# A change to a kernel

A Trainium2 kernel in raw Bass for eight cores. Each change is traced through the code before it is run; then its result is given, and at the end why.

## The inputs

From the reference program:

~~~python
D_MODEL = 1024
BATCH = 8
SEQ = 2048
DEPTH = 1
DEC_BATCH = 128
DEC_SEQ = 8
PAST_LEN = 16384
CONV_W = 4
LRU_WIDTH = D_MODEL
LRU_BLOCKS = 8
LRU_BLOCK = LRU_WIDTH // LRU_BLOCKS
LRU_C = 8.0
GDN_HEADS = 8
GDN_DK = 128
GDN_DV = 128
GDN_KEY_W = GDN_HEADS * GDN_DK
GDN_VAL_W = GDN_HEADS * GDN_DV
GDN_QKV_W = 2 * GDN_KEY_W + GDN_VAL_W
GDN_CHUNK = 64
NORM_EPS = 1e-6
IN_SPLITS = (LRU_WIDTH, LRU_WIDTH, GDN_QKV_W, GDN_VAL_W, GDN_HEADS, GDN_HEADS, D_MODEL, D_MODEL)
IN_WIDTH = sum(IN_SPLITS)
def setup_inputs(seed: int = 0) -> dict:
    key = jax.random.key(seed)
    ks = jax.random.split(key, 24)
    f32 = jnp.float32
    nrm = lambda k, shape, s: jax.random.normal(k, shape, f32) * s
    a_u = jax.random.uniform(ks[14], (DEPTH, LRU_WIDTH), f32, 0.9, 0.999)
    dt = jnp.exp(jax.random.uniform(ks[17], (DEPTH, GDN_HEADS), f32, np.log(0.001), np.log(0.1)))
    return {
        "x_prompt": nrm(ks[0], (BATCH, SEQ, D_MODEL), 1.0),
        "x_sample": nrm(ks[1], (DEC_BATCH, DEC_SEQ, D_MODEL), 1.0),
        "state_lru_conv": nrm(ks[2], (DEPTH, DEC_BATCH, CONV_W - 1, LRU_WIDTH), 1.0),
        "state_lru_h": nrm(ks[3], (DEPTH, DEC_BATCH, LRU_WIDTH), 0.5),
        "state_gdn_conv": nrm(ks[4], (DEPTH, DEC_BATCH, CONV_W - 1, GDN_QKV_W), 1.0),
        "state_gdn_S": nrm(ks[5], (DEPTH, DEC_BATCH, GDN_HEADS, GDN_DK, GDN_DV), 0.1),
        "norm_pre": 1.0 + nrm(ks[6], (DEPTH, D_MODEL), 0.05),
        "norm_post": 1.0 + nrm(ks[7], (DEPTH, D_MODEL), 0.05),
        "w_in": nrm(ks[8], (DEPTH, D_MODEL, IN_WIDTH), D_MODEL ** -0.5),
        "lru_conv_w": nrm(ks[9], (DEPTH, CONV_W, LRU_WIDTH), CONV_W ** -0.5),
        "lru_conv_b": nrm(ks[10], (DEPTH, LRU_WIDTH), 0.02),
        "lru_wa": nrm(ks[11], (DEPTH, LRU_BLOCKS, LRU_BLOCK, LRU_BLOCK), LRU_BLOCK ** -0.5),
        "lru_ba": nrm(ks[12], (DEPTH, LRU_WIDTH), 0.02),
        "lru_wx": nrm(ks[13], (DEPTH, LRU_BLOCKS, LRU_BLOCK, LRU_BLOCK), LRU_BLOCK ** -0.5),
        "lru_bx": nrm(ks[15], (DEPTH, LRU_WIDTH), 0.02),
        "lru_a_logit": jnp.log(a_u) - jnp.log1p(-a_u),
        "gdn_conv_w": nrm(ks[16], (DEPTH, CONV_W, GDN_QKV_W), CONV_W ** -0.5),
        "gdn_A_log": jnp.log(jax.random.uniform(ks[18], (DEPTH, GDN_HEADS), f32, 1.0, 16.0)),
        "gdn_dt_bias": dt + jnp.log(-jnp.expm1(-dt)),
        "gdn_norm_w": 1.0 + nrm(ks[19], (DEPTH, GDN_DV), 0.05),
        "w_br_lru": nrm(ks[20], (DEPTH, LRU_WIDTH, D_MODEL), LRU_WIDTH ** -0.5),
        "w_br_gdn": nrm(ks[21], (DEPTH, GDN_VAL_W, D_MODEL), GDN_VAL_W ** -0.5),
        "w_out": nrm(ks[22], (DEPTH, D_MODEL, D_MODEL), D_MODEL ** -0.5),
    }
~~~

## The kernel

This version passes the check below. Parts that the changes do not touch are left out, as marked.

~~~python
import numpy as np
import concourse.bass as bass
import concourse.mybir as mybir
from concourse.bass_utils import run_bass_kernel_spmd
from contextlib import ExitStack
F32 = mybir.dt.float32
BF16 = mybir.dt.bfloat16
F32R = mybir.dt.float32r
AF = mybir.ActivationFunctionType
ALU = mybir.AluOpType
NCORES = 8
D = 1024
KC = 8
NT = 17
TT = NT * 128
EPS = 1e-6
NV = 169
V_NPRE, V_LCW, V_LCB, V_LBA, V_LBX, V_LAL, V_GCW, V_GNW = 0, 8, 40, 48, 56, 64, 72, 168
SEGS = [(0, 512), (512, 1024), (1024, 1536), (1536, 2048), (2048, 2176)]
class Sig:
    def __init__(self, name, sem, base):
        self.name = name
        self.sem = sem
        self.base = base
        self.n = 0
    def up(self, ins, by=1):
        ins.then_inc(self.sem, by)
        self.n += by
        return self.n
class Eng:
    def __init__(self, e, seen):
        self.e = e
        self.seen = seen
    def wait_ge(self, sig, value):
        if value > self.seen.get(sig, 0):
            self.e.wait_ge(sig.sem, sig.base + value)
            self.seen[sig] = value
def levels(k):
    return 7 if k % 5 < 4 else 3
def gdn_order():
    when = []
    def put(t, *task):
        when.append((t, len(when), task))
    starts, burst = [], []
    tp = tc = th = 0.0
    ends = [(0.0, 0.0)] * 3
    for k in range(20):
# ... lines 48 to 52 left out
        tc = max(tc, tp + 36.0 * f, ends[-2][1] - (8.0 if k % 5 != 1 else 1.0))
        th = max(th, tc + 1.2 * (len(half) - 1) + 2.4 * (2 * levels(k) + 1 if full else 7))
        starts.append((tp, tc, th))
        tp += 36.0 * f
        tc = starts[-1][1] + 1.2 * (len(half) - 1) + 2.4 * (2 * levels(k) + 1 if full else 7)
        th += 36.0
        ends.append((tc, th))
    def next_burst(t):
        return min([b for b in burst if t < b < t + 14.0] + [t + 14.0]) if t < burst[-1] else t
    def post(t, last, k, x):
        put(t, "ors", k, x)
        t = max(t + 2.2, last + 0.6)
        put(t, "on", k, x)
        put(t + 1.8, "ont", k, x)
        put(t + 2.4, "go", k, x)
        return t + 1.8
    last = 0.0
    for k in range(20):
        s = k % 5
        full = s < 4
        f = 1.0 if full else 0.55
        tp, tc, th = starts[k]
        half = (0, 1) if full else (0,)
        gap, late = (4.3, 2.1) if full else (2.4, 1.2)
        for n, (hh, j) in enumerate(((0, 1), (1, 1), (0, 0), (1, 0), (0, 2), (1, 2))):
# ... lines 78 to 89 left out
        for hh in range(2):
# ... lines 91 to 110 left out
        for x in half:
# ... lines 112 to 124 left out
            for lv in range(2, levels(k) + 1):
# ... lines 126 to 128 left out
                    put(t + 0.6, "lb", k, x, lv)
                t += e
                if lv < levels(k) - 1:
                    put(t, "lx", k, x, lv)
                    put(t + 0.5, "lxe", k, x, lv)
                    t += e
            put(t, "uw", k, x)
            put(t + 0.5, "ub", k, x)
            put(t + 0.6, "wc", k, x)
        if full:
            for c in range(4):
                t = th + 9.0 * c
                x, cc = c // 2, c % 2
                if (s, c) == (0, 0):
                    put(t - 0.5, "s00", k)
                put(t, "cs", k, x, cc)
                put(t + 0.5, "cv", k, x, cc)
                put(t + 0.6, "qc", k, x, cc)
                put(t + 1.4, "co", k, x, cc)
                put(t + 1.9, "ce", k, x, cc)
                put(t + 2.7, "s16c", k, x, cc)
                if cc == 1:
                    put(t + 3.4, "os", k, x)
                    put(t + 6.0, "orr", k, x)
                    last = post(next_burst(t + 6.5) + 0.7, last, k, x)
        else:
            for hh in range(2):
                t = th + 20.0 * hh
                put(tc if hh == 0 else t - 7.0, "sq", k, hh)
                put(t, "s1", k, hh)
                put(t + 1.6, "s1c", k, hh)
                put(t + 2.2, "s2", k, hh)
                put(t + 2.8, "sv", k, hh)
                put(t + 3.3, "sc", k, hh)
                put(t + 3.4, "s3", k, hh)
                put(t + 3.9, "so", k, hh)
                for q4 in range(4):
                    put(t + 2.5 + 2.0 * q4, "km", k, hh, q4)
                    put(t + 4.6 + 2.0 * q4, "s4", k, hh, q4)
                    put(t + 5.2 + 2.0 * q4, "s5", k, hh, q4)
            t = th + 20.0 + 4.5
            put(t, "os", k, 0)
            put(t + 2.5, "orr", k, 0)
            last = post(next_burst(t + 3.0) + 0.7, last, k, 0)
    return [task for t, i, task in sorted(when)]
def lru_order():
    when = []
    def put(t, *task):
        when.append((t, len(when), task))
    at = [23.0 * (i // 5) + 5.2 * (i % 5) for i in range(42)]
    for i in range(40):
        g, s = i // 5, i % 5
        t, t1 = at[i], at[i + 1]
        put(t, "x", g, s)
        put(t - 1.0, "zi", g, s)
        put(t + 1.9, "za", g, s)
        put(t1 + 1.8, "cv", g, s)
        put(t + 2.8 if s < 4 else t + 1.0, "gt", g, s)
        put(t + 4.7 if s < 4 else t + 1.9, "sl", g, s)
        put(t + 5.4 if s < 4 else t + 2.5, "gm", g, s)
        put(t1 + 3.0, "xh", g, s)
        put(t1 + 3.7, "xf", g, s)
        put(t1 + 4.9, "ri", g, s)
        put(t1 + 5.5, "th", g, s)
        put(t1 + 6.9, "b1", g, s)
    for g in range(8):
        t = 23.0 * (g + 1)
        put(t - 6.0, "ea", g, 0)
# ... lines 197 to 208 left out
class K:
    def __init__(self):
        self.nc = bass.Bass("TRN2", target_bir_lowering=False)
        self.st = ExitStack()
        self.nsb = 0
        self.live, self.idle = [], []
        self.seen = {e: {} for e in ("pe", "act", "dve", "pool", "sp")}
    def sig(self, name):
        if self.idle:
            s = Sig(name, *self.idle.pop())
        else:
            s = Sig(name, self.st.enter_context(self.nc.semaphore(name)), 0)
        self.live.append(s)
        return s
    def dsig(self, name):
        return Sig(name, self.st.enter_context(self.nc.semaphore(name)), 0)
    def end_phase(self):
        self.idle += [(s.sem, s.base + s.n) for s in self.live]
        self.live = []
    def sb(self, ph, name, shape, dt=F32):
        self.nsb += 1
        return ph.enter_context(self.nc.sbuf_tensor("s%d_%s" % (self.nsb, name), shape, dt))
    def bank(self, i, a=0, b=512):
        return self.pst[i // 2][:, (i % 2) * 512 + a:(i % 2) * 512 + b]
    def bank16(self, i):
        return self.pst[i // 2][:, (i % 2) * 512:(i % 2) * 512 + 512].bitcast(BF16)
    def xsrc(self, i):
        return self.xp[i * 128:(i + 1) * 128, :] if i < 16 else self.xs
    def ydst(self, i):
        return self.yp[i * 128:(i + 1) * 128, :] if i < 16 else self.ys
    def build(self):
        nc, st = self.nc, self.st
        with st:
            self.io()
            self.pst = [st.enter_context(nc.psum_tensor("ps%d" % i, [128, 1024], F32)) for i in range(4)]
# ... lines 244 to 260 left out
    def io(self):
        nc = self.nc
        def i(name, shape):
            return nc.dram_tensor(name, shape, F32, kind="ExternalInput").ap()
        def o(name, shape):
            return nc.dram_tensor(name, shape, F32, kind="ExternalOutput").ap()
        self.xp, self.xs = i("xp", [2048, D]), i("xs", [128, D])
        self.slc, self.slh = i("slc", [48, D]), i("slh", [16, D])
        self.sgc, self.sgS = i("sgc", [48, 3072]), i("sgS", [16, 8, 128, 128])
        self.vecs_d, self.npost_d = i("vecs", [128, NV]), i("npost", [1, D])
        self.alog_d, self.dtb_d = i("alog", [1, 8]), i("dtb", [1, 8])
# ... lines 272 to 275 left out
        self.grow_d = [nc.dram_tensor("grow%d" % a, [48, TT], BF16, kind="Internal").ap() for a in range(2)]
# ... lines 277 to 281 left out
    def persistent(self):
# ... lines 283 to 287 left out
        self.W = [[sb(st, "w%d_%d" % (j, hh), [128, KC, 128], BF16) for j in range(4)] for hh in range(2)]
        self.w_in = [[self.dsig("w_in%d_%d" % (hh, j)) for j in range(4)] for hh in range(2)]
        self.mneg, self.mneg_b = sb(st, "mneg", [128, 128], BF16), sb(st, "mnegb", [128, 128], BF16)
        self.selc = sb(st, "selc", [128, 16])
# ... lines 292 to 295 left out
        self.egc, self.kdc = sb(st, "egc", [128, NT, 8]), sb(st, "kdc", [128, NT, 8])
        self.eglb, self.eglS = sb(st, "eglb", [128, 16, 8]), sb(st, "eglS", [128, 16, 8])
        self.stg_lc, self.stg_lh = sb(st, "stg_lc", [128, 8, 51]), sb(st, "stg_lh", [128, 8, 17])
    def load_w(self, e, hh, j, src):
        self.w_in[hh][j].up(e.dma_start(out=self.W[hh][j][:], in_=src), 16)
    def early(self, ph):
        sb = self.sb
        self.onesf = sb(ph, "onesf", [128, 128])
        self.uincl, self.lstr = sb(ph, "uincl", [128, 128]), sb(ph, "lstr", [128, 128])
        self.uincl_b, self.lstr_b = sb(ph, "uinclb", [128, 128]), sb(ph, "lstrb", [128, 128])
        self.negA, self.dtb = sb(ph, "negA", [128, 8]), sb(ph, "dtbs", [128, 8])
    def phase_a(self, ph):
        nc, sb = self.nc, self.sb
        NB = 4
        alog, clru = sb(ph, "alog", [128, 8]), sb(ph, "clru", [128, 8])
        blk, selT = sb(ph, "blk", [128, 128]), sb(ph, "selT", [16, 128])
        st_c, st_h = sb(ph, "st_c", [48, 3072 + D]), sb(ph, "st_h", [16, D])
        vecs_in, loaded, st_in = self.dsig("vecs_in"), self.dsig("const_in"), self.dsig("state_in")
        made, ident, masks, blkp, blks = self.sig("mask_step"), self.sig("identity"), self.sig("masks"), self.sig("blk_psum"), self.sig("blk_sbuf")
        stp, stc, consts, logA = self.sig("state_psum"), self.sig("state_copied"), self.sig("consts"), self.sig("exp_A")
# ... lines 316 to 353 left out
                def tri(t, sels):
                    made.up(e.memset(t[:], 1.0))
                    for pat, op, base, cm in sels:
                        q.wait_ge(made, made.n)
                        made.up(e.affine_select(out=t[:], in_=t[:], pattern=pat, compare_op=op, fill=0.0, base=base,
                                                channel_multiplier=cm))
# ... lines 360 to 424 left out
                def evac(i):
                    q.wait_ge(xtr, i + 1)
                    q.wait_ge(vecs_in, 16)
                    xns.up(e.tensor_tensor(out=self.xn[:, :, i * 128:(i + 1) * 128],
                                           in0=self.bank16(i % 2).rearrange("p (k t) -> p k t", t=128),
                                           in1=self.vecs[:, V_NPRE:V_NPRE + 8].unsqueeze(2).broadcast_to([128, KC, 128]), op=ALU.mult))
# ... lines 431 to 472 left out
                def zmm(i):
                    q.wait_ge(xns, i + 1)
                    for k in range(KC):
                        ins = e.matmul(self.bank(2, i * 16, i * 16 + 16), lhsT=self.xn[:, k, i * 128:(i + 1) * 128], rhs=wba[:, k, :],
                                       start=(k == 0), stop=(k == KC - 1))
                    zp.up(ins)
# ... lines 479 to 525 left out
    def phase_gdn(self, ph):
        nc, sb, sig = self.nc, self.sb, self.sig
        order = gdn_order()
        V = self.vecs
        num, S, units, wides = {}, {}, [], []
        for task in order:
# ... lines 532 to 552 left out
        halo = sb(ph, "ghalo", [128, 6, 4], F32R)
        sqb = [[sb(ph, "gsq%d_%d" % (hh, j), [128, 512], BF16) for j in range(2)] for hh in range(2)]
        row = [sb(ph, "grow%d" % i, [6, 2, 512], BF16) for i in range(2)]
        sums = sb(ph, "gsum", [128, 16])
        lsum, rr = (sums[:, 8 * a:8 * a + 8].rearrange("p (c h) -> p c h", h=2) for a in range(2))
        ir = [sb(ph, "gir%d" % i, [128, 4, 2]) for i in range(2)]
        qe = [sb(ph, "gqe%d" % i, [128, 4, 2]) for i in range(4)]
        lam = [sb(ph, "glam%d" % i, [128, 4, 2]) for i in range(3)]
        nlam = [sb(ph, "gnl%d" % i, [128, 4, 2]) for i in range(3)]
        kt, vr = ([sb(ph, "g%s%d" % (n, i), [128, 4, 128], BF16) for i in range(2)] for n in ("kt", "vr"))
        gD, gS = ([sb(ph, "g%s%d" % (n, i), [128, 4, 128]) for i in range(2)] for n in ("D", "S"))
        kg = [sb(ph, "gkg%d" % i, [128, 4, 128], BF16) for i in range(2)]
        py = [[sb(ph, "gpy%d_%d" % (j, i), [128, 4, 2, 128], BF16) for j in range(2)] for i in range(2)]
        pt = [[sb(ph, "gpt%d_%d" % (j, i), [128, 4, 128], BF16) for j in range(2)] for i in range(2)]
        kdec = [sb(ph, "gkd%d" % i, [128, 4, 128], BF16) for i in range(4)]
        aqk = [sb(ph, "gaq%d" % i, [128, 4, 128], BF16) for i in range(4)]
        wT = [sb(ph, "gwT%d" % i, [128, 4, 128], BF16) for i in range(3)]
        ub = [sb(ph, "gub%d" % i, [128, 4, 128]) for i in range(3)]
        vn, qs = sb(ph, "gvn", [128, 2, 128], BF16), sb(ph, "gqs", [128, 2, 128])
        ot = [sb(ph, "got%d" % i, [128, 4, 128]) for i in range(3)]
        on, junk = sb(ph, "gon", [128, 4, 128], BF16), sb(ph, "gjk", [128, 2, 128], BF16)
        ss4 = [sb(ph, "gss%d" % i, [128, 4]) for i in range(3)]
        s32, s16 = sb(ph, "s32", [128, 2, 128]), sb(ph, "s16", [128, 2, 128], BF16)
        s0 = sb(ph, "s0", [128, 16, 128])
        kdm = [sb(ph, "kdm%d" % i, [128, 4, 128], BF16) for i in range(2)]
        wq32 = sb(ph, "wq32", [128, 2, 16, 2, 8])
        wsq = sb(ph, "wsq", [128, 2, 128])
        s0_in, s0_out, pgs_out, row_in = self.dsig("s0_in"), self.dsig("s0_out"), self.dsig("pgs_out"), self.dsig("row_in")
        p_b, p_u, p_ws = sig("lv_b"), sig("u_psum"), sig("ws_psum")
        v_q, v_s32, dv, av, lv_ = sig("gram_q"), sig("s32"), sig("gdn_dve"), sig("gdn_act"), sig("gdn_pool")
        def done(*task):
            return S[task[0]], num[task]
        def before(n, *task):
            return S[task[0]], num[task] - n
        def seg(k):
            return k % 5
        def heads(k):
            return 2 * (k // 5)
        def nb(k):
            return 4 if seg(k) < 4 else 2
        def ntok(k):
            return SEGS[seg(k)][1] - SEGS[seg(k)][0]
        def tile0(k, x):
            return (SEGS[seg(k)][0] // 128) + 2 * x
        def bc(t, k, x):
            c, h = nb(k) // 2, heads(k)
            return t[:, tile0(k, x):tile0(k, x) + c, h:h + 2].unsqueeze(3).broadcast_to([128, c, 2, 128])
        def bs(t, k, x):
            c = nb(k) // 2
            return t[:, 2 * x:2 * x + c, :].unsqueeze(3).broadcast_to([128, c, 2, 128])
        def m3(t, k):
            return t[:].unsqueeze(1).broadcast_to([128, nb(k), 128])
        def m4(t, k):
            return t[:].unsqueeze(1).unsqueeze(1).broadcast_to([128, nb(k) // 2, 2, 128])
        def b4(ap):
            return ap.rearrange("p (c h) t -> p c h t", h=2)
        def v3(ap):
            return ap.rearrange("p (b t) -> p b t", t=128)
        def half(x, which):
            return 2 + 2 * x + which
        def kqv(k, x, b, a):
            c = 2 * x + b // 2
            return kq[k % 3][:, c, b % 2, a, :] if a is not None else kq[k % 3][:, c, b % 2, :, :].rearrange("p a t -> p (a t)")
        def freed(u):
            k, x = units[u]
            return done("co", k, x, 1) if seg(k) < 4 else done("s4", k, 1, 3)
        def chain_done(k):
            return freed(uidx[(k, 1 if seg(k) < 4 else 0)])
        def y_in(k, x, lv):
            return done("y0", k, x) if lv == 2 else done("ly", k, x, lv - 1)
        def pt_in(k, x, lv):
            return done("d1e", k, x) if lv == 2 else done("lb", k, x, lv - 1)
        def p_in(k, x, lv):
            return done("d1e", k, x) if lv == 2 else done("lxe", k, x, lv - 1)
        def zdone(k, hh, j):
            return done("zcd" if j == 0 else "zca", k, hh, j)
        def zslot(task):
            return num[("conv",) + task[1:]] - 1
        def wide_read(o):
            if o[0] == "proj":
                return zdone(*o[1:]) if o[3] < 3 else done("silu", *o[1:])
            if o[0] == "conv":
                return done("silu", *o[1:])
            if o[0] == "ssum":
                return done("ssc", *o[1:])
            if o[0] == "dec":
                return done("dexp", *o[1:])
            return done("go", *o[1:])
        def wbank(task):
            return wide[task] % 2
        def prior(nm, k, x):
            kk = k - 1 if x == 0 or seg(k - 1) < 4 else k - 2
            return done(nm, kk, x) if kk >= 0 else (S[nm], 0)
        def qs_read(task):
            i = reads.index(task)
            if i == 0:
                return S["ce"], 0
            o = reads[i - 1]
            return done("ce" if o[0] == "qc" else "so", *o[1:])
        def zcopy(q, task, copy, count):
            k, hh, j = task[1:]
            ci, n, blk = zslot(task), ntok(k), 8 * j + heads(k) + hh
            z, b = zbuf[ci % 3], wbank(("proj", k, hh, j))
            q.wait_ge(*done("proj", k, hh, j))
            q.wait_ge(S["conv"], ci - 2)
            if ci >= 3 and seg(convs[ci - 3][0]) < 3:
                q.wait_ge(*done("hs", *convs[ci - 3]))
            if seg(k) < 4:
                if seg(k) == 3:
                    count.up(copy(self.gcT[:, blk, 0:3], self.bank(b, n - 3, n)))
                S[task[0]].up(copy(z[:, 3:3 + n], self.bank(b, 0, n)))
            else:
                q.wait_ge(*done("zin", k, hh, j))
                p3 = self.bank(b, 0, 128).rearrange("p (s t) -> p s t", t=8)
                count.up(copy(self.gcT[:, blk, 3:51].rearrange("p (s i) -> p s i", i=3), p3[:, :, 5:8]))
                S[task[0]].up(copy(z[:, 0:176].rearrange("p (s t) -> p s t", t=11)[:, :, 3:11], p3))
        with nc.Block() as block:
            @block.sync
            def _(e):
                q = Eng(e, self.seen["sp"])
                for task in order:
                    nm, k = task[0], task[1]
                    if nm == "rows":
                        h, c0, n = heads(k), SEGS[seg(k)][0], ntok(k)
                        if k >= 1:
                            q.wait_ge(*done("dec", k - 1, 1 if seg(k - 1) < 4 else 0))
                        for d, t in ((self.grow_d[0], row[0]), (self.grow_d[1], row[1])):
                            row_in.up(e.dma_start(out=t[:, :, 0:n], in_=d[h * 6:h * 6 + 12, c0:c0 + n].rearrange("(h r) t -> r h t", r=6)), 16)
                    elif nm == "sq":
                        hh = task[2]
                        q.wait_ge(s0_out, 64 * (num[task] - 1))
                        s0_in.up(e.dma_start(out=s0[:], in_=self.sgS[:, heads(k) + hh, :, :].rearrange("s k v -> k s v")), 16)
                    elif nm == "s5":
                        hh, q4 = task[2:]
                        q.wait_ge(*done(*task))
                        s0_out.up(e.dma_start(out=self.o_sgs[q4 * 4:(q4 + 1) * 4, heads(k) + hh, :, :].rearrange("s k v -> k s v"),
                                              in_=s0[:, q4 * 4:(q4 + 1) * 4, :]), 16)
                    elif nm == "s16c" and seg(k) == 3 and task[2:] == (1, 1):
                        q.wait_ge(v_s32, num[("ce",) + task[1:]])
                        pgs_out.up(e.dma_start(out=self.o_pgs[heads(k):heads(k) + 2].rearrange("h k v -> k h v"), in_=s32[:]), 16)
                q.wait_ge(s0_out, 64 * 8)
                q.wait_ge(pgs_out, 16 * 4)
            @block.gpsimd
            def _(e):
                q = Eng(e, self.seen["pool"])
                def diag(pr, hh, j):
                    blk = 8 * j + 2 * pr + hh
                    w4 = V[:, V_GCW:V_GCW + 96].rearrange("p (i b) -> p i b", b=24)[:, :, blk:blk + 1].broadcast_to([128, 4, 128])
                    return e.tensor_tensor(out=dg[hh][j][:], in0=self.idf[:].unsqueeze(1).broadcast_to([128, 4, 128]), in1=w4, op=ALU.mult)
                for hh, j in ((0, 1), (1, 1), (0, 0), (1, 0), (0, 2), (1, 2)):
                    d = lv_.up(diag(0, hh, j))
                for task in order:
                    nm, k = task[0], task[1]
                    if nm == "zin":
                        hh, j = task[2:]
                        ci, blk = zslot(task), 8 * j + heads(k) + hh
                        z = zbuf[ci % 3]
                        q.wait_ge(S["conv"], ci - 2)
                        if seg(k) == 0:
                            i = e.memset(z[:, 0:3].bitcast(F32), 0.0)
                        elif seg(k) < 4:
                            q.wait_ge(*done("hs", k - 1, hh, j))
                            i = e.tensor_copy(out=z[:, 0:3], in_=halo[:, hh * 3 + j, 0:3])
                        else:
# ... lines 717 to 740 left out
                    elif nm == "lam":
                        c, h = ntok(k) // 128, heads(k)
                        q.wait_ge(*done("rs", k))
                        if k >= 3:
# ... lines 745 to 749 left out
                    elif nm == "lms":
# ... lines 751 to 753 left out
                        q.wait_ge(*done("lam", k))
                        d = lv_.up(e.tensor_tensor(out=b4(gS[x][:, 0:n, :]), in0=m4(usm, k), in1=bs(lam[k % 3], k, x), op=ALU.mult))
                        q.wait_ge(lv_, d)
                        q.wait_ge(*done("dexp", k, x))
                        S[nm].up(e.tensor_tensor(out=gS[x][:, 0:n, :], in0=gS[x][:, 0:n, :], in1=gD[x][:, 0:n, :], op=ALU.mult))
                    elif nm == "kgd":
                        x = task[2]
                        u, n = uidx[(k, x)], nb(k)
                        q.wait_ge(*done("ktc", k, x))
                        q.wait_ge(*prior("uw", k, x))
                        if u >= 4:
                            q.wait_ge(*freed(u - 4))
# ... lines 766 to 768 left out
                    elif nm == "y0":
                        x, n = task[2], nb(k)
                        q.wait_ge(v_q, num[("qa", k, x)])
                        S[nm].up(e.tensor_tensor(out=py[x][1][:, 0:n, 1, :], in0=m3(self.idb, k), in1=py[x][0][:, 0:n, 0, :], op=ALU.subtract))
                    elif nm == "s00":
                        if k > 0:
                            q.wait_ge(pgs_out, 16 * (k // 5))
                            q.wait_ge(*done("cs", k - 2, 1, 1))
                        lv_.up(e.memset(s32[:], 0.0))
# ... lines 778 to 781 left out
                    elif nm == "sq":
                        hh = task[2]
                        q.wait_ge(S["s1"], num[task] - 2)
                        S[nm].up(e.tensor_copy(out=wq32[:, hh, :, 1, :], in_=kqv(k, 0, hh, 1).rearrange("p (s t) -> p s t", t=8)))
                    elif nm == "km":
                        hh, q4 = task[2:]
                        g, u = num[task] - 1, uidx[(k, 0)]
                        q.wait_ge(S["s4"], g - 1)
                        q.wait_ge(*done("kgd", k, 0))
                        S[nm].up(e.tensor_tensor(out=kdm[g % 2][:], in0=kdec[u % 4][:, hh, :].unsqueeze(1).broadcast_to([128, 4, 128]),
                                                 in1=self.selc[:, q4 * 4:q4 * 4 + 4].unsqueeze(2).broadcast_to([128, 4, 128]), op=ALU.mult))
            @block.tensor
            def _(e):
                q = Eng(e, self.seen["pe"])
                b6 = b7 = None
                def free_bank(task):
                    i = wide[task]
                    if i >= 2:
                        q.wait_ge(*wide_read(wides[i - 2]))
                    return i % 2
                for task in order:
# ... lines 803 to 811 left out
                    elif nm == "conv":
# ... lines 813 to 818 left out
                        for i4 in range(4):
                            if seg(k) < 4:
                                src, dst = z[:, i4:i4 + n], self.bank(b, 0, n)
                            else:
                                src = z[:, 0:176].rearrange("p (s t) -> p s t", t=11)[:, :, i4:i4 + 8]
                                dst = self.bank(b, 0, 128).rearrange("p (s t) -> p s t", t=8)
                            i = e.matmul(dst, lhsT=dg[hh][j][:, i4, :], rhs=src, start=(i4 == 0), stop=(i4 == 3))
                        S[nm].up(i)
                    elif nm == "ssum":
# ... lines 828 to 835 left out
                    elif nm == "dec":
                        x, n = task[2], nb(k)
                        mk = self.mneg if seg(k) < 4 else self.mneg_b
                        q.wait_ge(row_in, 32 * (k + 1))
                        b = free_bank(task)
                        e.matmul(v3(self.bank(b, 0, n * 128)), lhsT=self.idb[:], rhs=m3(mk, k), start=True, stop=False)
# ... lines 842 to 868 left out
                    elif nm == "pt":
                        x, n = task[2], nb(k)
                        q.wait_ge(*done("qa", k, x))
                        for b in range(n):
                            i = e.transpose(out=self.bank16(half(x, 0))[:, b * 128:(b + 1) * 128], in_=py[x][0][:, b, 0, :], identity=self.idb[:])
                        S[nm].up(i)
                    elif nm == "d1":
                        x, n = task[2], nb(k)
                        q.wait_ge(*done("ptc", k, x))
                        for b in range(n):
                            e.matmul(self.bank(half(x, 0), b * 128, b * 128 + 128), lhsT=pt[x][0][:, b, :], rhs=py[x][0][:, b, 0, :], start=True, stop=True)
                        for b in range(n):
                            i = e.matmul(self.bank(half(x, 1), b * 128, b * 128 + 128), lhsT=py[x][0][:, b, 0, :], rhs=pt[x][0][:, b, :], start=True, stop=True)
                        S[nm].up(i)
                    elif nm == "lz":
# ... lines 884 to 889 left out
                        for b in range(n):
                            i = e.matmul(self.bank(half(x, 0), b * 128, b * 128 + 128), lhsT=pt[x][rd][:, b, :], rhs=py[x][rd][:, b, 1, :], start=True, stop=True)
                        S[nm].up(i)
                        if lv < levels(k):
                            for b in range(n):
                                i = e.matmul(self.bank(half(x, 1), b * 128, b * 128 + 128), lhsT=py[x][rd][:, b, 0, :], rhs=pt[x][rd][:, b, :],
                                             start=True, stop=True)
                            p_b.up(i)
                    elif nm == "lx":
# ... lines 899 to 901 left out
                        for b in range(n):
                            i = e.matmul(self.bank(half(x, 0), b * 128, b * 128 + 128), lhsT=pt[x][rd][:, b, :], rhs=py[x][rd][:, b, 0, :], start=True, stop=True)
                        S[nm].up(i)
                    elif nm == "uw":
                        x = task[2]
                        n, L = nb(k), levels(k)
                        q.wait_ge(*done("ly", k, x, L))
                        for b in range(n):
                            i = e.matmul(self.bank(half(x, 0), b * 128, b * 128 + 128), lhsT=py[x][L % 2][:, b, 1, :], rhs=vr[x][:, b, :], start=True, stop=True)
                        p_u.up(i)
                        q.wait_ge(*done("kgd", k, x))
                        q.wait_ge(*done("lb", k, x, L - 1))
                        for b in range(n):
                            i = e.matmul(self.bank(half(x, 1), b * 128, b * 128 + 128), lhsT=kg[x][:, b, :], rhs=py[x][L % 2][:, b, 1, :], start=True, stop=True)
                        S[nm].up(i)
                    elif nm == "cs":
# ... lines 918 to 923 left out
                            q.wait_ge(*b7)
                        for hh in range(2):
                            i = e.matmul(self.bank(6, hh * 128, hh * 128 + 128), lhsT=wT[u % 3][:, cc * 2 + hh, :], rhs=s16[:, hh, :], start=True, stop=True)
                        p_ws.up(i)
                        for hh in range(2):
                            i = e.matmul(self.bank(7, hh * 128, hh * 128 + 128), lhsT=kqv(k, x, cc * 2 + hh, 1), rhs=s16[:, hh, :], start=True, stop=True)
                        S[nm].up(i)
                    elif nm == "co":
                        x, cc = task[2:]
                        u = uidx[(k, x)]
                        q.wait_ge(*done("cv", k, x, cc))
                        q.wait_ge(*done("kgd", k, x))
                        for hh in range(2):
                            i = e.matmul(self.bank(6, 256 + hh * 128, 384 + hh * 128), lhsT=kdec[u % 4][:, cc * 2 + hh, :], rhs=vn[:, hh, :], start=True, stop=True)
                        for hh in range(2):
                            i = e.matmul(self.bank(6, hh * 128, hh * 128 + 128), lhsT=aqk[u % 4][:, cc * 2 + hh, :], rhs=vn[:, hh, :], start=True, stop=True)
                        S[nm].up(i)
                        b6, b7 = done("ce", k, x, cc), done("qc", k, x, cc)
                    elif nm == "ont":
                        x, n = task[2], nb(k)
                        q.wait_ge(*done("on", k, x))
                        b = free_bank(task)
                        for t in range(n):
                            i = e.transpose(out=self.bank16(b)[:, t * 128:(t + 1) * 128], in_=on[:, t, :], identity=self.idb[:])
                        S[nm].up(i)
                    elif nm == "s1":
                        hh = task[2]
                        q.wait_ge(s0_in, 16 * num[task])
                        q.wait_ge(*done("sq", k, hh))
                        q.wait_ge(*done("wc", k, 0))
                        q.wait_ge(*b6)
                        for t in range(16):
                            i = e.matmul(self.bank(6, t * 16, t * 16 + 16), lhsT=s0[:, t, :], rhs=wq32[:, hh, t, :, :].rearrange("p a t -> p (a t)"),
                                         start=True, stop=True)
                        S[nm].up(i)
                    elif nm == "s2":
                        q.wait_ge(*done("s1c", *task[1:]))
                        q.wait_ge(*b7)
                        e.transpose(out=self.bank(7, 0, 128), in_=wsq[:, 0, :], identity=self.idf[:])
                        S[nm].up(e.transpose(out=self.bank(7, 128, 256), in_=wsq[:, 1, :], identity=self.idf[:]))
                    elif nm == "s3":
                        hh, u = task[2], uidx[(k, 0)]
                        q.wait_ge(*done("sv", k, hh))
                        S[nm].up(e.matmul(self.bank(6, 0, 128), lhsT=aqk[u % 4][:, hh, :], rhs=vn[:, hh, :], start=True, stop=True))
                        b6 = b7 = done("so", k, hh)
                    elif nm == "s4":
                        hh, q4 = task[2:]
                        g = num[task] - 1
                        q.wait_ge(*done("km", k, hh, q4))
                        q.wait_ge(*(b7 if q4 % 2 == 0 else b6))
                        for t in range(4):
                            i = e.matmul(self.bank(7 if q4 % 2 == 0 else 6, t * 128, t * 128 + 128), lhsT=kdm[g % 2][:, t, :], rhs=vn[:, hh, :],
                                         start=True, stop=True)
                        S[nm].up(i)
                        if q4 % 2 == 0:
                            b7 = done("s5", k, hh, q4)
                        else:
                            b6 = done("s5", k, hh, q4)
            @block.vector
            def _(e):
                q = Eng(e, self.seen["dve"])
                for task in order:
# ... lines 986 to 999 left out
                    elif nm == "qa":
# ... lines 1001 to 1004 left out
                        q.wait_ge(*done("lms", k, x))
                        v_q.up(e.tensor_tensor(out=py[x][0][:, 0:n, 0, :], in0=g4[:, :, 0, :], in1=gS[x][:, 0:n, :], op=ALU.mult))
                        if u >= 4:
                            q.wait_ge(*freed(u - 4))
                        S[nm].up(e.tensor_tensor(out=aqk[u % 4][:, 0:n, :], in0=g4[:, :, 1, :], in1=gD[x][:, 0:n, :], op=ALU.mult))
                    elif nm == "d1e":
                        x, n = task[2], nb(k)
                        q.wait_ge(*done("d1", k, x))
                        dv.up(e.tensor_copy(out=py[x][1][:, 0:n, 0, :], in_=v3(self.bank(half(x, 0), 0, n * 128))))
                        S[nm].up(e.tensor_copy(out=pt[x][1][:, 0:n, :], in_=v3(self.bank(half(x, 1), 0, n * 128))))
                    elif nm == "ly":
# ... lines 1016 to 1018 left out
                        q.wait_ge(*y_in(k, x, lv))
                        S[nm].up(e.tensor_tensor(out=py[x][lv % 2][:, 0:n, 1, :], in0=v3(self.bank(half(x, 0), 0, n * 128)),
                                                 in1=py[x][(lv - 1) % 2][:, 0:n, 1, :], op=ALU.add))
                    elif nm == "ub":
                        x = task[2]
# ... lines 1024 to 1037 left out
                    elif nm == "ce":
# ... lines 1039 to 1043 left out
                        for hh in range(2):
                            hd = heads(k) + hh
                            i = e.scalar_tensor_tensor(out=s32[:, hh, :], in0=s32[:, hh, :], scalar=self.eglb[:, t, hd:hd + 1],
                                                       in1=self.bank(6, 256 + hh * 128, 384 + hh * 128), op0=ALU.mult, op1=ALU.add)
                            (dv if hh == 0 else v_s32).up(i)
# ... lines 1049 to 1051 left out
                        for hh in range(2):
                            hd = heads(k) + hh
                            i = e.scalar_tensor_tensor(out=ot[o % 3][:, cc * 2 + hh, :], in0=qs[:, hh, :], scalar=self.egc[:, t, hd:hd + 1],
                                                       in1=self.bank(6, hh * 128, hh * 128 + 128), op0=ALU.mult, op1=ALU.add)
                            (dv if hh == 0 else S[nm]).up(i)
# ... lines 1057 to 1071 left out
                    elif nm == "go":
                        x, n, h = task[2], nb(k), heads(k)
                        c0, c, b = tile0(k, x) * 128, nb(k) // 2, wbank(("ont", k, x))
                        q.wait_ge(*done("ont", k, x))
                        for hh in range(2):
                            q.wait_ge(*done("silu", k, hh, 3))
                            dst = self.gdn_out[:, h + hh, c0:c0 + c * 128].rearrange("p (c t) -> p c t", t=128)
                            i = e.scalar_tensor_tensor(out=dst, in0=self.bank16(b)[:, 0:n * 128].rearrange("p (c h t) -> p c h t", h=2, t=128)[:, :, hh, :],
                                                       scalar=V[:, V_GNW:V_GNW + 1], in1=dst, op0=ALU.mult, op1=ALU.mult)
                            (dv if hh == 0 else S[nm]).up(i)
                    elif nm == "sv":
                        hh, u = task[2], uidx[(k, 0)]
                        q.wait_ge(*done("s2", k, hh))
                        q.wait_ge(*done("ub", k, 0))
                        S[nm].up(e.scalar_tensor_tensor(out=vn[:, hh, :], in0=self.bank(7, 0, 128), scalar=nlam[k % 3][:, 0, hh:hh + 1],
                                                        in1=ub[u % 3][:, hh, :], op0=ALU.mult, op1=ALU.add))
                    elif nm == "so":
                        hh, hd = task[2], heads(k) + task[2]
                        o = num[("os", k, 0)] - 1
                        q.wait_ge(*done("s3", k, hh))
                        q.wait_ge(*done("sc", k, hh))
                        q.wait_ge(S["os"], o - 2)
                        q.wait_ge(S["on"], o - 2)
                        S[nm].up(e.scalar_tensor_tensor(out=ot[o % 3][:, hh, :], in0=qs[:, hh, :], scalar=self.egc[:, 16, hd:hd + 1],
                                                        in1=self.bank(6, 0, 128), op0=ALU.mult, op1=ALU.add))
                    elif nm == "s5":
                        hh, q4 = task[2:]
                        hd = heads(k) + hh
                        q.wait_ge(*done("s4", k, hh, q4))
                        for t in range(4):
                            z = q4 * 4 + t
                            i = e.scalar_tensor_tensor(out=s0[:, z, :], in0=s0[:, z, :], scalar=self.eglS[:, z, hd:hd + 1],
                                                       in1=self.bank(7 if q4 % 2 == 0 else 6, t * 128, t * 128 + 128), op0=ALU.mult, op1=ALU.add)
                            (dv if t < 3 else S[nm]).up(i)
            @block.scalar
            def _(e):
                q = Eng(e, self.seen["act"])
                for task in order:
                    nm, k = task[0], task[1]
                    if nm == "zca":
                        zcopy(q, task, lambda o, i: e.copy(out=o, in_=i), av)
                    elif nm == "silu":
                        hh, j = task[2:]
                        c0, c1 = SEGS[seg(k)]
                        n, c = c1 - c0, (c1 - c0) // 128
                        if j == 3:
                            q.wait_ge(*done("proj", k, hh, j))
                            src, dst = self.bank(wbank(("proj", k, hh, j)), 0, n), self.gdn_out[:, heads(k) + hh, c0:c1]
                        else:
                            q.wait_ge(*done("conv", k, hh, j))
                            src = v3(self.bank(wbank(("conv", k, hh, j)), 0, n))
                            if j == 2:
                                if k >= 2:
                                    q.wait_ge(*done("tr", k - 2, 1 if seg(k - 2) < 4 else 0))
                                dst = vf[k % 2][:, 0:c, hh, :]
                            else:
                                if k >= 3:
                                    q.wait_ge(*chain_done(k - 3))
                                dst = kq[k % 3][:, 0:c, hh, 1 - j, :]
                        S[nm].up(e.activation(out=dst, in_=src, func=AF.Silu))
                    elif nm == "dexp":
                        x, n = task[2], nb(k)
                        q.wait_ge(*done("dec", k, x))
                        q.wait_ge(*prior("qa", k, x))
                        S[nm].up(e.activation(out=gD[x][:, 0:n, :], in_=v3(self.bank(wbank(("dec", k, x)), 0, n * 128)), func=AF.Exp))
                    elif nm == "rs":
                        c = ntok(k) // 128
# ... lines 1139 to 1162 left out
                    elif nm == "lxe":
                        x, lv = task[2:]
                        n = nb(k)
                        q.wait_ge(*done("lx", k, x, lv))
                        S[nm].up(e.copy(out=py[x][lv % 2][:, 0:n, 0, :], in_=v3(self.bank(half(x, 0), 0, n * 128))))
                    elif nm == "wc":
                        x = task[2]
                        u, n = uidx[(k, x)], nb(k)
                        q.wait_ge(*done("uw", k, x))
                        if seg(k) < 4:
                            if u >= 3:
                                q.wait_ge(*freed(u - 3))
                            S[nm].up(e.copy(out=wT[u % 3][:, 0:n, :], in_=v3(self.bank(half(x, 1), 0, n * 128))))
                        else:
                            q.wait_ge(S["s1"], 2 * (k // 5))
                            src = self.bank(half(x, 1), 0, 256).rearrange("p (h s t) -> p h s t", h=2, t=8)
                            av.up(e.copy(out=wq32[:, 0, :, 0, :], in_=src[:, 0, :, :]))
                            S[nm].up(e.copy(out=wq32[:, 1, :, 0, :], in_=src[:, 1, :, :]))
                    elif nm == "os":
                        x, n = task[2], nb(k)
# ... lines 1183 to 1211 left out
    def phase_lru(self, ph):
# ... lines 1213 to 1215 left out
        num, S = {}, {}
        for task in order:
# ... lines 1218 to 1232 left out
        def done(*task):
            return S[task[0]], num[task]
        def before(n, *task):
            return S[task[0]], num[task] - n
        def half(s):
            return 0 if s < 2 else 1
        def cols(s):
            c = SEGS[s][0] - 1024 * half(s)
            return slice(c, c + SEGS[s][1] - SEGS[s][0])
        def ntok(s):
            return SEGS[s][1] - SEGS[s][0]
        def ab(g, h):
            w = 1024 + 128 * h
            return ra[(2 * g + h) % 3][:, 0:w], bb[(2 * g + h) % 3][:, 0:w]
        def ab_free(q, g, h):
            u = 2 * g + h - 3
            if u >= 0:
                q.wait_ge(*done("sc", u // 2, u % 2))
        def slot(g, s):
            return num[("x", g, s)] - 1
        def z3(t):
            return t[:, 0:176].rearrange("p (s t) -> p s t", t=11)
        def s8(ap):
            return ap.rearrange("p (s t) -> p s t", t=8)
        def zcopy(q, g, s, copy, count):
            i, n = slot(g, s), ntok(s)
            z, p = zb[i % 3], self.bank(i % 2, 0, n)
            q.wait_ge(*done("x", g, s))
            q.wait_ge(S["cv"], i - 2)
            q.wait_ge(S["zi"], i - 1)
            if s == 3:
                count.up(copy(self.stg_lc[:, g, 0:3], self.bank(i % 2, 509, 512)))
            if s == 4:
                count.up(copy(self.stg_lc[:, g, 3:51].rearrange("p (s i) -> p s i", i=3), s8(p)[:, :, 5:8]))
                return copy(z3(z)[:, :, 3:11], s8(p))
            return copy(z[:, 3:3 + n], p)
        def zc_done(i):
            _, g, s = xs[i]
            return done("za", g, s)
        xs = [task for task in order if task[0] == "x"]
        with nc.Block() as block:
# ... lines 1274 to 1276 left out
                def diag(g):
                    w4 = V[:, V_LCW:V_LCW + 32].rearrange("p (i b) -> p i b", b=8)[:, :, g:g + 1].broadcast_to([128, 4, 128])
                    l_dg.up(e.tensor_tensor(out=dg[g % 2][:], in0=self.idf[:].unsqueeze(1).broadcast_to([128, 4, 128]), in1=w4, op=ALU.mult))
# ... lines 1280 to 1317 left out
            def _(e):
                q = Eng(e, self.seen["pe"])
                for task in order:
# ... lines 1321 to 1344 left out
                    elif nm == "ri":
# ... lines 1346 to 1348 left out
                        q.wait_ge(*done("xh", g, s))
                        q.wait_ge(S["th"], i)
                        e.matmul(self.bank(6, 0, n), lhsT=W[1][0][:, g, :], rhs=xh[i % 2][:, 0:n], start=True, stop=True)
                        S[nm].up(e.matmul(self.bank(7, 0, n), lhsT=W[1][1][:, g, :], rhs=xh[i % 2][:, 0:n], start=True, stop=True))
            @block.scalar
            def _(e):
                q = Eng(e, self.seen["act"])
                for task in order:
# ... lines 1357 to 1378 left out
                    elif nm == "ea":
                        h = s
                        a = ab(g, h)[0]
                        q.wait_ge(*done("th", g, 1 if h == 0 else 4))
                        S[nm].up(e.activation(out=a, in_=a, func=AF.Exp, scale=self.hc[:, g:g + 1], bias=self.hc[:, g:g + 1]))
                    elif nm == "sq":
# ... lines 1385 to 1388 left out
            def _(e):
                q = Eng(e, self.seen["dve"])
                for task in order:
# ... lines 1392 to 1404 left out
                    elif nm == "b1":
                        i, n, h = slot(g, s), ntok(s), half(s)
                        q.wait_ge(*done("th", g, s))
                        q.wait_ge(*done("xf", g, s))
                        ab_free(q, g, h)
# ... lines 1410 to 1446 left out
    def phase_out(self, ph):
        nc, sb, sig = self.nc, self.sb, self.sig
        NB = 4
# ... lines 1450 to 1466 left out
        NU = len(units)
        src = [self.xn, self.xn, self.lru_out, self.gdn_out]
        def weights(c, j):
            hh, i, n = place[c % 2][j]
            return W[hh][i], w_in[hh][i], 16 * (n + c // 2 + 1)
# ... lines 1472 to 1475 left out
                def load(c, which):
                    for j in which:
                        t, s, n = weights(c, j)
                        s.up(e.dma_start(out=t[:], in_=(self.winr[48 + c], self.winr[56 + c], self.wbl_d[c], self.wbg_d[c])[j]), 16)
# ... lines 1480 to 1496 left out
                def load(i):
                    xr_in[i % NB].up(e.dma_start(out=xr[i % NB], in_=self.xsrc(i)), 16)
# ... lines 1499 to 1615 left out
_NC_CACHE = {}
def _program():
    if "nc" not in _NC_CACHE:
        _NC_CACHE["nc"] = K().build()
    return _NC_CACHE["nc"]
def _f(a):
    return np.ascontiguousarray(a, dtype=np.float32)
def kernel(x_prompt, x_sample, state_lru_conv, state_lru_h, state_gdn_conv, state_gdn_S,
# ... lines 1624 to 1654 left out
    R = res.results
# ... lines 1656 to 1668 left out
~~~

## The check

Each version is built for the chip and then run in the instruction-level simulator with its race detector on. The run must end, and the outputs must be finite and agree with the reference within bounds. A version can fail by a data race, a semaphore race, a deadlock, NaN or inf, wrong values, a read of memory that it has not written, or a refusal by the build. The simulator fills memory that was never written with NaN and refuses most reads of bytes that still belong to an earlier tile. The race detector takes semaphore waits and drains, with what follows from them, as order. Queue order serves between TensorE's matmuls and transposes, except in the row-tile case below; on another engine it does not order a compute instruction's write after an earlier compute instruction's read, whatever the distance. It also counts as data races, when nothing orders them, two engines on one PSUM bank and 32-partition quadrant, reads included; two matmuls from different row tiles of one tiling mode into one bank and quadrant; and two Pool instructions in which different Q7 cores both read or both write the same 16 partitions, the cores being counted from each operand's start partition. A wait on an engine's compute instruction covers its earlier compute instructions. Most reads of SBUF or PSUM bytes last written under another tensor's name are refused, padding included.

## Change 1, to the kernel above

~~~diff
--- before.py
+++ after.py
@@ -153,7 +153,7 @@
                     last = post(next_burst(t + 6.5) + 0.7, last, k, x)
         else:
             for hh in range(2):
-                t = th + 20.0 * hh
+                t = th + (20.0 if k < 19 else 12.0) * hh
                 put(tc if hh == 0 else t - 7.0, "sq", k, hh)
                 put(t, "s1", k, hh)
                 put(t + 1.6, "s1c", k, hh)
@@ -166,7 +166,7 @@
                     put(t + 2.5 + 2.0 * q4, "km", k, hh, q4)
                     put(t + 4.6 + 2.0 * q4, "s4", k, hh, q4)
                     put(t + 5.2 + 2.0 * q4, "s5", k, hh, q4)
-            t = th + 20.0 + 4.5
+            t = th + (20.0 if k < 19 else 12.0) + 4.5
             put(t, "os", k, 0)
             put(t + 2.5, "orr", k, 0)
             last = post(next_burst(t + 3.0) + 0.7, last, k, 0)
@@ -577,9 +577,13 @@
         kdm = [sb(ph, "kdm%d" % i, [128, 4, 128], BF16) for i in range(2)]
         wq32 = sb(ph, "wq32", [128, 2, 16, 2, 8])
         wsq = sb(ph, "wsq", [128, 2, 128])
-        s0_in, s0_out, pgs_out, row_in = self.dsig("s0_in"), self.dsig("s0_out"), self.dsig("pgs_out"), self.dsig("row_in")
+        s0_in, last_in, s0_out, pgs_out, row_in = self.dsig("s0_in"), self.dsig("s0_last_in"), self.dsig("s0_out"), self.dsig("pgs_out"), self.dsig("row_in")
         p_b, p_u, p_ws = sig("lv_b"), sig("u_psum"), sig("ws_psum")
         v_q, v_s32, dv, av, lv_ = sig("gram_q"), sig("s32"), sig("gdn_dve"), sig("gdn_act"), sig("gdn_pool")
+        def s0v(k, hh, q4):
+            if (k, hh) == (19, 1):
+                return (gD[1][:], gS[1][:], *(py[1][a][:].rearrange("p b a t -> p (b a t)").bitcast(F32).rearrange("p (b t) -> p b t", t=128) for a in range(2)))[q4]
+            return s0[:, q4 * 4:q4 * 4 + 4, :]
         def done(*task):
             return S[task[0]], num[task]
         def before(n, *task):
@@ -680,13 +684,19 @@
                             row_in.up(e.dma_start(out=t[:, :, 0:n], in_=d[h * 6:h * 6 + 12, c0:c0 + n].rearrange("(h r) t -> r h t", r=6)), 16)
                     elif nm == "sq":
                         hh = task[2]
-                        q.wait_ge(s0_out, 64 * (num[task] - 1))
-                        s0_in.up(e.dma_start(out=s0[:], in_=self.sgS[:, heads(k) + hh, :, :].rearrange("s k v -> k s v")), 16)
+                        src = self.sgS[:, heads(k) + hh, :, :].rearrange("s k v -> k s v")
+                        if (k, hh) == (19, 1):
+                            q.wait_ge(*done("uw", 18, 1))
+                            for q4 in range(4):
+                                last_in.up(e.dma_start(out=s0v(k, hh, q4), in_=src[:, q4 * 4:q4 * 4 + 4, :]), 16)
+                        else:
+                            q.wait_ge(s0_out, 64 * (num[task] - 1))
+                            s0_in.up(e.dma_start(out=s0[:], in_=src), 16)
                     elif nm == "s5":
                         hh, q4 = task[2:]
                         q.wait_ge(*done(*task))
                         s0_out.up(e.dma_start(out=self.o_sgs[q4 * 4:(q4 + 1) * 4, heads(k) + hh, :, :].rearrange("s k v -> k s v"),
-                                              in_=s0[:, q4 * 4:(q4 + 1) * 4, :]), 16)
+                                              in_=s0v(k, hh, q4)), 16)
                     elif nm == "s16c" and seg(k) == 3 and task[2:] == (1, 1):
                         q.wait_ge(v_s32, num[("ce",) + task[1:]])
                         pgs_out.up(e.dma_start(out=self.o_pgs[heads(k):heads(k) + 2].rearrange("h k v -> k h v"), in_=s32[:]), 16)
@@ -948,12 +958,12 @@
                         S[nm].up(i)
                     elif nm == "s1":
                         hh = task[2]
-                        q.wait_ge(s0_in, 16 * num[task])
+                        q.wait_ge(*((s0_in, 16 * num[task]) if (k, hh) != (19, 1) else (last_in, 64)))
                         q.wait_ge(*done("sq", k, hh))
                         q.wait_ge(*done("wc", k, 0))
                         q.wait_ge(*b6)
                         for t in range(16):
-                            i = e.matmul(self.bank(6, t * 16, t * 16 + 16), lhsT=s0[:, t, :], rhs=wq32[:, hh, t, :, :].rearrange("p a t -> p (a t)"),
+                            i = e.matmul(self.bank(6, t * 16, t * 16 + 16), lhsT=s0v(k, hh, t // 4)[:, t % 4, :], rhs=wq32[:, hh, t, :, :].rearrange("p a t -> p (a t)"),
                                          start=True, stop=True)
                         S[nm].up(i)
                     elif nm == "s2":
@@ -1100,7 +1110,7 @@
                         q.wait_ge(*done("s4", k, hh, q4))
                         for t in range(4):
                             z = q4 * 4 + t
-                            i = e.scalar_tensor_tensor(out=s0[:, z, :], in0=s0[:, z, :], scalar=self.eglS[:, z, hd:hd + 1],
+                            i = e.scalar_tensor_tensor(out=s0v(k, hh, q4)[:, z % 4, :], in0=s0v(k, hh, q4)[:, z % 4, :], scalar=self.eglS[:, z, hd:hd + 1],
                                                        in1=self.bank(7 if q4 % 2 == 0 else 6, t * 128, t * 128 + 128), op0=ALU.mult, op1=ALU.add)
                             (dv if t < 3 else S[nm]).up(i)
             @block.scalar
~~~

### Trace

1. Hunks in order.
 - `gdn_order`: for k=19 the offset of hh=1 goes from 20.0 to 12.0.
 - `gdn_order`: the `os`/`orr`/post time of k=19 moves by the same 8.0.
 - Setup: new DMA semaphore `last_in`, and `s0v`, which maps (19,1) quarters to `gD[1]`, `gS[1]`, `py[1][0]`, `py[1][1]`, and every other case to slices of `s0`.
 - Sync `sq`: for (19,1), a wait on `uw(18,1)` and four loads on `last_in`, in place of the `s0_out` wait and one load on `s0_in`.
 - Sync `s5`: the store source becomes `s0v`.
 - PE `s1`: the wait and the `lhsT` are altered.
 - DVE `s5`: `out` and `in0` become `s0v` views.
 The PSUM banks stay as they were.

2. Order after the first two hunks. With T = th of k=19, hh=0 has `s1` at T, `so` at T+3.9, `s4` at T+4.6, 6.6, 8.6, 10.6 and `s5` at T+5.2, 7.2, 9.2, 11.2. For hh=1, `sq` is now at T+5, `s1` at T+12, `s1c` at T+13.6, `s2` at T+14.2, `so` at T+15.9, and `s5` at T+17.2 to T+23.2. Only `sq` moves in among the hh=0 tasks: it comes before the `s5` at T+5.2. The last hh=0 task, T+11.2, still comes before the hh=1 `s1`. `os` is at T+16.5, after `so` at T+15.9, the same 0.6 gap as at 23.9 and 24.5. Some lines of `gdn_order` are left out, burst times among them.

3. Can the post tasks of k=18 and k=19 swap? `th += 36.0` gives T ≥ th18+36. The x=1 post of 18 begins no later than th18+33.5+14+0.7 = th18+48.2, or T+12.2, so its `on` falls at T+14.4 or before. Post(19) starts from T+19.5 or later, and its `on` is at least `last + 0.6`. `on`, `ont` and `go` keep unit order. `so` waits for `on` at o-2, which is the count through (17,1); that task sits at th17+50.4 at the latest, at most th18+14.4, far before `so`. No engine is made to wait on a task later in its own queue.

4. Shapes and views. `gD` and `gS` are [128,4,128] F32, exactly one quarter of `s0`. `py` is [128,4,2,128] BF16: 1024 elements, 2048 bytes, which `bitcast(F32)` turns into 512 elements and the last rearrange into [128,4,128]. The flattened axes are contiguous, so the view is regular. The tuple has 2+2 entries, and `q4` 0..3 indexes all. DMA in and out stay F32 to F32, so HWDGE makes no cast. The matmul pairs F32 `lhsT` with F32 `wq32`. DVE still has one PSUM input, `in1`, and one SBUF tensor. `t // 4`, `t % 4` gives quarter 0 slot 0 at t=0, quarter 1 slot 3 at t=7, quarter 3 slot 3 at t=15. In `s5`, z % 4 equals t. The DRAM quarter `src[:, q4*4:q4*4+4, :]` goes to the same quarter and returns to `o_sgs[q4*4:...]`. No tensor is added in SBUF.

5. Do the borrowed buffers still have users when the loads land? k=19 has seg 4, so only x=0 units; every printed use there indexes `gD[x]`, `gS[x]`, `py[x]` with x=0. The last x=1 unit is (18,1), with levels 7.
 - `gD[1]`: ACT `dexp` writes it, Pool `lms` waits for that and reads it, and DVE `qa` waits for `lms` and reads it into `aqk` in the op that raises `S["qa"]`.
 - `gS[1]`: `lms` writes it and `qa` reads it.
 - PE `pt` waits for `done("qa",18,1)`, and `uw` comes later on PE. So the increment of `uw` follows all these accesses.

6. `py[1]` has more users. Pool `y0` reads `py[1][0]` and writes `py[1][1]`; `ly` at level 2 waits for `y0` through `y_in`. `d1e` writes `py[1][1]` on DVE, before any `ly`. ACT `lxe` at lv 2..5 writes plane 0; its last, lv=5, must be covered. `p_in(k,x,6)` names `done("lxe",k,x,5)`, and `lz` at 6 reads `py[x][rd]` plane 0, but the wait lines of `lz` are left out; the printed helper shows the intended wait. PE matmuls of `lz`, `lx` and `d1` precede `uw`; the Trainium skill's TensorE page states that MATMULs start and complete in program order. `ly(7)` on DVE reads `py[1][0]` and writes `py[1][1]`, and `uw` waits for `ly` at L=7. `uw` itself reads `py[1][1]` plane 1, and its increment sits on the last of its matmuls, after those of `p_u`. Nothing printed later touches `py[1]`: `ub` and `wc` read PSUM. The sync wait therefore orders the four DMA writes after every printed use.

7. Can sync hang on that wait? `sq(19,1)` lies at T+5, well after `uw(18,1)`, whose chain ends before th18. The loads it holds back are first needed by `s1(19,1)` at T+12. Stores at T+5.2 onward queue behind a wait that is long met.

8. Semaphore counts. `s0_in` receives seven loads; `s1(19,0)` has num 7 and waits 112. `s1(19,1)` waits 64 on `last_in`, the total of its four loads, so no partial total can satisfy it; the DMA page says that only the full increment means that all data landed. `s0_out` is waited at 384 by `sq(19,0)`, when exactly 24 stores have been issued in the sync queue, and at 512 in the end: 8×4×16. Both are complete sums.

9. The removed wait also went with something: formerly `s1(19,1)` implied that all hh=0 stores had finished. Does anything else lean on it? Bank 6 at `s1(19,1)` is guarded by `b6`, set to `done("s5",19,0,3)`, and bank 7 at `s2` by `b7`, `done("s5",19,0,2)`. A DVE wait covers earlier DVE work, so `so(19,0)` is done with `qs` and `ot`. `wsq`: `s2(19,0)` precedes `s1(19,1)` on PE, and `s1c` follows `s1`, its own wait lines being left out. `vn` is split by hh. `kdm` keeps its `s4` wait at g-1. The hh=0 stores read `s0`, which no one now rewrites.

10. The Pool `sq(19,1)` moves up to T+5. It writes `wq32[:,1,:,1,:]` after S["s1"] ≥ 6, which covers `s1(14,1)`, the last reader. It reads q data of k=19; Pool has already executed `y0(19,0)`, which waits on `qa`, behind the gram over that data, and `lam`, which waits `rs`. `s1(19,1)` waits for `sq` and for `wc`. Its neighbours are `km` instructions on other tiles, all on 128 partitions with matching cores.

11. Data into `s5`: `last_in` ≥ 64, then PE `s1`, then PE `s4`, whose increment DVE waits for. Thus the DVE rewrite follows both the DMA and the PE reads of `s0v`. The store waits for `done("s5",...)`, which sits on t=3 and covers t=0..2. All 512 floats per partition of each borrowed tensor are written by DMA under that tensor's own name before the first read.

12. Weighing. Riskiest is the DMA write over `py[1]` and `gD[1]`/`gS[1]`; `q.wait_ge(*done("uw", 18, 1))` closes it, with `ly(7)` and PE order behind it. The residue is left-out code that might touch these tiles, and one more semaphore whose total cannot be formed here. The forecast is a pass.

Verdict before the run: it passes the check (chance of passing: 88 in 100).

### Result

The version passed the check. It also gave the right result on a Trainium2 chip.

## Why change 1 passed

A near version failed with a semaphore race:

~~~text
SemaphoreRace: SP (I-928) increments semaphore 178:s0_in from 112 to 128 and is not ordered after PE (I-10377)'s wait for it >= 112, which can be met by SP (I-924) (incremented it to 112) and also by this update: on hardware the wait may pass after either.
~~~

From that version to this one:

~~~diff
--- before.py
+++ after.py
@@ -154,5 +154,5 @@
         else:
             for hh in range(2):
-                t = th + (20.0 if k < 19 else 11.0) * hh
+                t = th + (20.0 if k < 19 else 12.0) * hh
                 put(tc if hh == 0 else t - 7.0, "sq", k, hh)
                 put(t, "s1", k, hh)
@@ -167,5 +167,5 @@
                     put(t + 4.6 + 2.0 * q4, "s4", k, hh, q4)
                     put(t + 5.2 + 2.0 * q4, "s5", k, hh, q4)
-            t = th + (20.0 if k < 19 else 11.0) + 4.5
+            t = th + (20.0 if k < 19 else 12.0) + 4.5
             put(t, "os", k, 0)
             put(t + 2.5, "orr", k, 0)
@@ -578,5 +578,5 @@
         wq32 = sb(ph, "wq32", [128, 2, 16, 2, 8])
         wsq = sb(ph, "wsq", [128, 2, 128])
-        s0_in, s0_out, pgs_out, row_in = self.dsig("s0_in"), self.dsig("s0_out"), self.dsig("pgs_out"), self.dsig("row_in")
+        s0_in, last_in, s0_out, pgs_out, row_in = self.dsig("s0_in"), self.dsig("s0_last_in"), self.dsig("s0_out"), self.dsig("pgs_out"), self.dsig("row_in")
         p_b, p_u, p_ws = sig("lv_b"), sig("u_psum"), sig("ws_psum")
         v_q, v_s32, dv, av, lv_ = sig("gram_q"), sig("s32"), sig("gdn_dve"), sig("gdn_act"), sig("gdn_pool")
@@ -689,5 +689,5 @@
                             q.wait_ge(*done("uw", 18, 1))
                             for q4 in range(4):
-                                s0_in.up(e.dma_start(out=s0v(k, hh, q4), in_=src[:, q4 * 4:q4 * 4 + 4, :]), 16)
+                                last_in.up(e.dma_start(out=s0v(k, hh, q4), in_=src[:, q4 * 4:q4 * 4 + 4, :]), 16)
                         else:
                             q.wait_ge(s0_out, 64 * (num[task] - 1))
@@ -959,5 +959,5 @@
                     elif nm == "s1":
                         hh = task[2]
-                        q.wait_ge(s0_in, 16 * num[task] if (k, hh) != (19, 1) else s0_in.n)
+                        q.wait_ge(*((s0_in, 16 * num[task]) if (k, hh) != (19, 1) else (last_in, 64)))
                         q.wait_ge(*done("sq", k, hh))
                         q.wait_ge(*done("wc", k, 0))
~~~

The easiest place to break was the count on which `s1(19,0)` waits. Its line `(s0_in, 16 * num[task])` asks for 112. In the passing kernel the eighth load came after `q.wait_ge(s0_out, 64 * (num[task] - 1))`, that is 448. Those stores follow `s5`, `s4` and `s1` of hh=0, so PE's wait was already over. The change replaces that wait by `q.wait_ge(*done("uw", 18, 1))`, which does not order the new loads after `s1(19,0)`.

The near version put those loads on `s0_in`. The message shows SP's I-928 raising it from 112 to 128 with nothing ordering this after PE's wait for 112 (I-10377, likely that of `s1(19,0)`). I-924 is the increment that should meet it. Here `last_in.up(` keeps `s0_in` at seven loads, 7 × 16 = 112, and `(last_in, 64)` waits for all four loads.

The rule comes from the message. The Trainium skill's DMA page gives the mechanism: engines finish separately, so a later DMA's partial increments can fill an earlier count. The near version on a chip: not run.

The borrowed bytes are safe because `uw(18,1)` follows their last printed uses.

The trace in hindsight. The forecast was right. Step 8 decided it: seven loads on `s0_in` against a wait of 112, and four on `last_in` against 64. Step 9 looked for what leaned on the removed wait and listed banks and buffers; the semaphore order that it had also given was met only by the counts of step 8.



Step 6 rested on the left-out wait of `lz`, step 7 on left-out `uw` times, step 9 on the left-out waits of `s1c`, and step 10 on the left-out place of `y0(19,0)` in the order. The simulator pass settles these for the checker, and the build settles step 12's doubt about one more semaphore.

To carry over. When a change drops the wait that held a DMA back until an earlier reader had passed, check whether the DMA still raises the semaphore on which that reader waits. Where a wait counts only some of the loads that may now be in flight together, one cure is a separate semaphore for the others, each semaphore waited for at its full total; another is a wait that again orders the issue of the others after the reader's wait.
